# A change to a kernel

A Trainium2 kernel in Tile. Each change is traced through the code before it is run; then its result is given, and at the end why.

## The inputs

From the reference program:

~~~python
D_MODEL = 1024
BATCH = 1
SEQ = 256
DEPTH = 2
D_CONV = D_MODEL
D_HYENA = D_MODEL
N_BRANCHES = 2
CONV_WIDTH = 3
HYENA_ORDER = 2
N_DIRECTIONS = 2
POS_BANDS = 16
POS_EMB_DIM = 1 + 2 * POS_BANDS
FILTER_HIDDEN = 64
DECAY_TARGET = 1e-2
FAST_DECAY_PCT = 0.3
SLOW_DECAY_PCT = 1.5
PROJ_COLS = 3 * D_CONV + (HYENA_ORDER + 1) * D_HYENA + N_BRANCHES * D_MODEL
D_FF = 2816
N_EXPERTS = 8
TOP_K = 2
D_FF_EXPERT = 3584
N_DENSE = (DEPTH + 1) // 2
N_MOE = DEPTH // 2
DEEPNORM_ALPHA = (2 * DEPTH) ** 0.25
DEEPNORM_BETA = (8 * DEPTH) ** -0.25
LN_EPS = 1e-5
kernel_name = "hybrid_shortconv_hyena_moe_deepnorm_encoder"
_drawn_inputs = setup_inputs
def setup_inputs(seed: int = 0) -> dict:
    key = jax.random.key(seed)
    ks = iter(jax.random.split(key, 32))
    def nrm(shape, scale):
        return jax.random.normal(next(ks), shape, jnp.float32) * scale
    D = D_MODEL
    return {
        "x": nrm((BATCH, SEQ, D), 1.0),
        "ln_in_g": 1.0 + nrm((D,), 0.01),
        "ln_in_b": nrm((D,), 0.01),
        "w_in": nrm((DEPTH, D, PROJ_COLS), D ** -0.5),
        "conv_a_w": nrm((DEPTH, CONV_WIDTH, D_CONV), CONV_WIDTH ** -0.5),
        "conv_h_w": nrm((DEPTH, CONV_WIDTH, (HYENA_ORDER + 1) * D_HYENA), CONV_WIDTH ** -0.5),
        "conv_h_b": nrm((DEPTH, (HYENA_ORDER + 1) * D_HYENA), 0.01),
        "flt_w1": nrm((DEPTH, POS_EMB_DIM, FILTER_HIDDEN), POS_EMB_DIM ** -0.5),
        "flt_b1": nrm((DEPTH, FILTER_HIDDEN), 0.01),
        "flt_freq": 1.0 + nrm((DEPTH, FILTER_HIDDEN), 0.01),
        "flt_w2": nrm((DEPTH, FILTER_HIDDEN, FILTER_HIDDEN), FILTER_HIDDEN ** -0.5),
        "flt_b2": nrm((DEPTH, FILTER_HIDDEN), 0.01),
        "flt_w3": nrm((DEPTH, FILTER_HIDDEN, N_DIRECTIONS * D_HYENA), FILTER_HIDDEN ** -0.5),
        "hyena_bias": nrm((DEPTH, D_HYENA), 1.0),
        "w_a_out": nrm((DEPTH, D_CONV, D), D_CONV ** -0.5),
        "w_h_out": nrm((DEPTH, D_HYENA, D), D_HYENA ** -0.5),
        "w_o": nrm((DEPTH, D, D), DEEPNORM_BETA * D ** -0.5),
        "ln_mix_g": 1.0 + nrm((DEPTH, D), 0.01),
        "ln_mix_b": nrm((DEPTH, D), 0.01),
        "ffn_w1": nrm((N_DENSE, D, D_FF), D ** -0.5),
        "ffn_w3": nrm((N_DENSE, D, D_FF), D ** -0.5),
        "ffn_w2": nrm((N_DENSE, D_FF, D), DEEPNORM_BETA * D_FF ** -0.5),
        "moe_router": nrm((N_MOE, D, N_EXPERTS), D ** -0.5),
        "moe_w1": nrm((N_MOE, N_EXPERTS, D, D_FF_EXPERT), D ** -0.5),
        "moe_w3": nrm((N_MOE, N_EXPERTS, D, D_FF_EXPERT), D ** -0.5),
        "moe_w2": nrm((N_MOE, N_EXPERTS, D_FF_EXPERT, D), DEEPNORM_BETA * D_FF_EXPERT ** -0.5),
        "ln_ffn_g": 1.0 + nrm((DEPTH, D), 0.01),
        "ln_ffn_b": nrm((DEPTH, D), 0.01),
    }
def setup_inputs(seed=0):
    import zlib
    import numpy as np
    out = dict(_drawn_inputs(seed))
    spreads = {}
    factors = {'ln_in_g': 3.069,
     'ln_in_b': 3.227,
     'conv_h_b': 4.553,
     'flt_b1': 5.908,
     'flt_freq': 8.0,
     'flt_b2': 4.606,
     'ln_mix_g': 3.035,
     'ln_mix_b': 2.723,
     'ln_ffn_g': 3.389,
     'ln_ffn_b': 3.378}
    for name, (base, spread) in spreads.items():
        noise = np.random.default_rng([zlib.crc32(name.encode()), seed]).standard_normal(out[name].shape)
        drawn = base * np.exp(spread * noise) if base else spread * noise
        out[name] = __import__('jax').numpy.asarray(drawn.astype(out[name].dtype))
    for name, factor in factors.items():
        out[name] = (out[name] * factor).astype(out[name].dtype)
    return out
~~~

## The kernel

This version passes the check below. Parts that the changes do not touch are left out, as marked.

~~~python
import math
from contextlib import ExitStack
import numpy as np
import concourse.bass as bass
import concourse.tile as tile
from concourse import mybir
from concourse.bass import ds
F32 = mybir.dt.float32
F32R = mybir.dt.float32r
BF16 = mybir.dt.bfloat16
I32 = mybir.dt.int32
U32 = mybir.dt.uint32
AF = mybir.ActivationFunctionType
ALU = mybir.AluOpType
P = 128
S = 256
D = 1024
KT = D // P
DEPTH = 2
N_LN = 1 + 2 * DEPTH
NF = 22
NE = 8
NG = 7
NX = 2
NB = 7
NH = 6
HALF = 1024
CAP = 96
LEAN = {"ranks": (0, 1, 5, 2, 6, 3, 4, 7), "wide": (1, 2, 3, 4), "units": ((0,), (1, 2), (3, 4), (5,), (6, 7))}
FULL = {"ranks": (0, 6, 1, 2, 7, 3, 4, 5), "wide": (0, 1, 2, 3, 4, 5), "units": ((0,), (1, 2), (3, 4), (5,), (6,), (7,))}
ALPHA = (2 * DEPTH) ** 0.25
LN_EPS = 1e-5
MAGIC = 12582912.0
TWO_PI = 2.0 * math.pi
# ... lines 35 to 38 left out
PI_F = float(np.nextafter(np.float32(math.pi), np.float32(0)))
V_LN = 0
V_CAW = V_LN + N_LN * 2 * KT
V_CHW = V_CAW + DEPTH * 3 * 8
V_CHB = V_CHW + DEPTH * 3 * 24
V_BIAS = V_CHB + DEPTH * 24
V_RT = V_BIAS + DEPTH * 8
V_N = V_RT + KT * NE
A_ORDER = [(j, w) for j in range(4) for w in range(3)]
class Weights:
    def __init__(self, tc, nc, wt_pool, hl_pool, nbuf, ahead):
        self.nc, self.hlp = nc, hl_pool
        self.src, self.raw, self.parts = [], {}, {}
        self.nd = self.ns = self.nu = 0
        self.ahead = ahead
        self.tc, self.after = tc, ()
        self.ins = []
        self.halved = ()
        self.whole = None
        self.free = [(lambda: wt_pool.tile([P, 2048], F32, name="wt"), True)] * nbuf
    def extend(self, alloc, n, stays=True):
        new = [lambda t=alloc(): t for _ in range(n)]
        self.free = [(t, stays) for t in new] + self.free
        self.load()
        return new
    def fork(self):
        w = Weights(self.tc, self.nc, None, None, 0, 0)
        w.src, w.raw, w.free = self.src, dict(self.raw), list(self.free)
        w.nd, w.nu, w.whole, w.halved = self.nd, self.nu, self.whole, self.halved
        return w
    def add(self, ap):
        self.src.append(ap)
    def chunk(self, n):
        return self.src[n]() if callable(self.src[n]) else self.src[n]
# ... lines 73 to 86 left out
    def split(self, upto):
        ins = ()
        while self.ns < min(upto, 2 * (len(self.src) if self.whole is None else self.whole)):
# ... lines 90 to 92 left out
            hl = self.hlp.tile([P, 2, HALF], F32R, name="hl", tag="hl")
# ... lines 94 to 107 left out
        return ins
    def behind(self, back=0):
        st = ExitStack()
        for i in self.ins[-1 - back]:
            st.enter_context(self.tc.issue_after(i))
        return st
    def next(self, mixed=False):
        n = self.nu
        self.nu += 1
        def cols(o, w):
            h, o = 2 * n + o // HALF, o % HALF
            self.split((2 * n if mixed else h) + 1 + self.ahead)
            self.parts.pop(2 * n - 1, None)
            if not mixed:
                self.parts.pop(h - 1, None)
            return tuple(p[:, o:o + w] for p in self.parts[h])
        return cols
def whole(W):
    n = W.nu
    W.nu += 1
    W.load(n + 1)
    t, a = W.raw[n]
    def done():
        del W.raw[n]
        if a[1]:
            W.free.append(a)
        W.load()
    return t, done
def hilo(nc, hi, lo, src):
    a = nc.scalar.activation(hi, src, AF.Copy)
    v = nc.vector.tensor_tensor(out=lo, in0=src, in1=hi.bitcast(F32), op=ALU.subtract)
    return a.ins, v.ins
def mm3(nc, out, lhs, rhs, start, stop):
    (ah, al), (bh, bl) = lhs, rhs
    nc.tensor.matmul(out, ah, bh, start=start, stop=False)
    nc.tensor.matmul(out, ah, bl, start=False, stop=False)
    nc.tensor.matmul(out, al, bh, start=False, stop=stop)
def down_order(last):
    if last:
        return [(k, tt, hf) for tt in range(2) for hf in range(2) for k in range(2)]
    return [(k, tt, hf) for k in range(2) for tt in range(2) for hf in range(2)]
def groups(g):
    return [q for q in (2 * g, 2 * g + 1) if q < NG]
NS = (NG + 1) // 2
def add_moe(W, items, up, down):
    prev = None
    def downs(e, g):
        for c in range(2):
            for q in groups(g):
                W.add(down(e, 2 * q + c))
# ... lines 158 to 166 left out
def body(tc, nc, x, vec, rows, fg, winT, zT, fw1, fw2, fb, fw3, w_in, w_ao, w_ho, w_o, w13, w2,
# ... lines 168 to 170 left out
    consts = ctx.enter_context(tc.tile_pool(name="consts", bufs=1))
    hp = ctx.enter_context(tc.tile_pool(name="hp", bufs=1))
    small = ctx.enter_context(tc.tile_pool(name="small", bufs=4))
    psum = ctx.enter_context(tc.tile_pool(name="psum", bufs=1, space=bass.MemoryType.PSUM))
    def mm_bank(shape=(P, 2, 256)):
        t = psum.tile(list(shape), F32, name="mm", tag="mm", bufs=3)
        return t
    def acc_bank(shape=(P, 512)):
        t = psum.tile(list(shape), F32, name="acc", tag="acc", bufs=4)
        return t
    def tp_bank(shape=(P, 4, P)):
        t = psum.tile(list(shape), F32, name="tp", tag="tp", bufs=1)
        return t
    def warm(n, after=None):
        if not n:
            return
        t = mm_bank([P, 4, P])
        with ExitStack() as st:
            if after is not None:
                st.enter_context(tc.issue_after(after.ins))
            for _ in range(n):
                nc.tensor.matmul(t, ones_b, ones_b[:, None, :].to_broadcast([P, 4, P]), start=True, stop=True)
    dctx = ExitStack()
    wts = dctx.enter_context(tc.tile_pool(name="wts", bufs=3, side="right"))
    hls = dctx.enter_context(tc.tile_pool(name="hls", bufs=NH, side="right"))
    big = ctx.enter_context(tc.tile_pool(name="big", bufs=NB))
    mix = ExitStack()
    xp = mix.enter_context(tc.tile_pool(name="xp", bufs=1))
    tmp = mix.enter_context(tc.tile_pool(name="tmp", bufs=10))
    def big8(shape, dt=F32):
        t = big.tile(list(shape), dt, name="big", tag="big")
        return t
    def t2k(shape=(P, 2, 256), dt=F32):
        t = tmp.tile(list(shape), dt, name="t2k", tag="t2k")
        return t
    n_t = big8([P, 2, D])
    for tt in range(2):
        for hf in range(2):
            c = slice(hf * 512, (hf + 1) * 512)
            nc.sync.dma_start(n_t[:, tt, c], x[tt, :, c])
    vec_s = consts.tile([P, V_N], F32)
    id_s = consts.tile([P, P], F32)
    nc.sync.dma_start(id_s, cst[0])
    cst_s = consts.tile([P, 3, P], F32)
    tri_s, ones_s, iota_s = (cst_s[:, q] for q in range(3))
    zT_s = xp.tile([33, S], F32)
    fw1_s = xp.tile([33, DEPTH, 64], F32)
    fw2_s = xp.tile([64, DEPTH, P], F32)
    fb_s = xp.tile([P, DEPTH, 3], F32)
    tri_b = consts.tile([P, P], BF16)
    ones_b = consts.tile([P, P], BF16)
    mhalf = consts.tile([P, 2], F32)
    nc.vector.memset(ones_b, 1.0)
    nc.vector.memset(mhalf, -0.5)
    def ln_g(i):
        return vec_s[:, V_LN + i * 2 * KT:V_LN + i * 2 * KT + KT]
    def ln_b(i):
        return vec_s[:, V_LN + i * 2 * KT + KT:V_LN + (i + 1) * 2 * KT]
    def vcol(base, i):
        return vec_s[:, base + i:base + i + 1]
    W = Weights(tc, nc, wts, hls, 3, NH - 1)
# ... lines 232 to 253 left out
    W.whole = len(W.src)
    m_items = [(e, g) for e in range(NE) for g in range(NS)]
    order = {}
    def of_rank(t, e, *q):
        if e == 0:
            return t[(0, *q)]
        return lambda: t[(ds(order[order["plan"]["ranks"][e]], 1), *q)].rearrange("o p f -> (o p) f")
    add_moe(W, m_items, lambda e, g, c: of_rank(m13, e, g, c), lambda e, c: of_rank(m2, e, c))
    W.halved = (0, len(W.src) - 1)
# ... lines 263 to 269 left out
    ff = xp.tile([P, 2, 4, P], F32R)
    gg = xp.tile([P, 4, 2, P], F32R)
    fl = xp.tile([P, S], F32R)
# ... lines 273 to 275 left out
    def sin_of(ps, l):
        b, which, n = ps[1], ps[2], ps[3]
        a = t2k([n, 256])
        nc.vector.tensor_scalar(out=a, in0=ps[0], scalar1=fb_s[:n, l, which:which + 1],
                                scalar2=fb_s[:n, l, 1:2], op0=ALU.add, op1=ALU.mult)
        q = t2k([n, 256])
        nc.vector.tensor_scalar(out=q, in0=a, scalar1=1.0 / TWO_PI, scalar2=MAGIC, op0=ALU.mult, op1=ALU.add)
        nc.vector.tensor_scalar(out=q, in0=q, scalar1=-MAGIC, scalar2=None, op0=ALU.add)
        for c in (C1, C2, C3):
            nc.vector.scalar_tensor_tensor(out=a, in0=q, scalar=-c, in1=a, op0=ALU.mult, op1=ALU.add)
        last["sin"] = nc.vector.tensor_scalar(out=a, in0=a, scalar1=-PI_F, scalar2=PI_F, op0=ALU.max, op1=ALU.min)
        last["sina"] = nc.scalar.activation(b, a, AF.Sin)
    kern = {}
    def flt_bank(l, shape=(P, 2, 256)):
        return acc_bank(shape) if l == 0 else mm_bank(shape)
    def flt_h(l, which):
# ... lines 292 to 298 left out
        ps = flt_bank(l, [n, S])
        nc.tensor.matmul(ps, lhs, rhs, start=True, stop=True)
        t = xp.tile([n, S], F32, name="fh", tag="fh")
# ... lines 302 to 304 left out
        else:
            fs[l] = xp.tile([P, S], F32R, name="fr", tag="fr"), fl
            nc.scalar.activation(fs[l][0], t, AF.Copy)
            nc.vector.tensor_tensor(out=fl[:64], in0=t[:64], in1=fs[l][0][:64].bitcast(F32), op=ALU.subtract)
    def flt_load(l, ct):
        if ct < 8:
            wn = tmp.tile([P, S], F32, name="wn", tag="wn", bufs=3)
            nc.sync.dma_start(wn, winT[ct])
            w3 = tmp.tile([P, 2, P], F32, name="w3", tag="w3", bufs=2)
            nc.sync.dma_start(w3, fw3[l, ct])
            fs[l, "w", ct] = wn, w3
    def flt_w(l, ct):
        if (l, "w", ct) in fs:
            wn, w3 = fs.pop((l, "w", ct))
            wr = tmp.tile([P, 2, P], F32R, name="wr", tag="wr", bufs=2)
            with tc.issue_after(last["sina"].ins):
                nc.scalar.activation(wr, w3, AF.Copy)
            nc.vector.tensor_tensor(out=wr[64:], in0=w3[64:], in1=wr[64:].bitcast(F32), op=ALU.subtract)
            fs[l, "p", ct] = wn, wr
            flt_load(l, ct + 2)
    def flt_c(l, ct):
        flt_w(l, ct)
        wn, wr = fs.pop((l, "p", ct))
        ps = flt_bank(l)
# ... lines 329 to 335 left out
        ss = small.tile([P, 2], F32, name="ss", tag="ss")
# ... lines 337 to 339 left out
        rn = small.tile([P, 2], F32, name="rn", tag="rn")
# ... lines 341 to 348 left out
    def flt_t(l, ct):
        q = ct // 2
        if ct % 2 == 0:
            fs[l, "k", q] = big8([P, 2, 2, 2, 256], F32R)
        kq = fs[l, "k", q]
        sd = fs.pop((l, "sd", ct))
        tb = acc_bank([P, 2, 2, P]) if l == 0 else tp_bank([P, 2, 2, P])
        for s in range(2):
            for pt in range(2):
                nc.tensor.transpose(tb[:, s, pt], sd[:, s, pt::2], id_s)
        c = slice((ct % 2) * P, (ct % 2 + 1) * P)
        hilo(nc, kq[:, 0, :, :, c], kq[:, 1, :, :, c], tb)
# ... lines 361 to 379 left out
            def combine(re=re, a=a, b=b):
                nc.vector.tensor_tensor(out=kk[:, re, 0, c], in0=b, in1=a, op=ALU.add)
                nc.vector.tensor_tensor(out=kk[:, re, 1, c], in0=a, in1=b, op=ALU.subtract)
# ... lines 383 to 388 left out
    def fill():
        if steps:
            for f, *a in steps.pop(0):
                f(*a)
    h_t = hp.tile([P, 2, D], F32, name="h_t", tag="h_t")
    last = {}
    def stats(t, tt):
        st = small.tile([P, 2, 6], F32, name="st", tag="st")
        for hf in range(2):
            nc.vector.bn_stats(out=st[:, hf], in_=t[:, tt, hf * 512:(hf + 1) * 512])
        mv = small.tile([P, 2], F32, name="mv", tag="mv")
        nc.vector.bn_aggr(out=mv, in_=st)
        rs = small.tile([P, 1], F32, name="rs", tag="rs")
        nc.vector.tensor_scalar(out=rs, in0=mv[:, 1:2], scalar1=LN_EPS, scalar2=None, op0=ALU.add)
        last["pow"] = nc.gpsimd.tensor_tensor(out=rs, in0=rs, in1=mhalf[:, 0:1], op=ALU.pow)
        return mv, rs
    def norm(t, tt):
        mv, rs = stats(t, tt)
        for hf in range(2):
            c = slice(hf * 512, (hf + 1) * 512)
            last["norm"] = nc.vector.tensor_scalar(out=t[:, tt, c], in0=t[:, tt, c], scalar1=mv[:, 0:1], scalar2=rs,
                                                   op0=ALU.subtract, op1=ALU.mult)
    gb = {}
    def load_gb(i):
        t = big8([P, 2, D])
        src = rows[i]
        with tc.issue_after(last["pow"].ins):
            nc.gpsimd.dma_start(t, bass.AP(tensor=src.tensor, offset=src.offset, ap=[[0, P], [D, 2], [1, D]]))
        gb[i] = t
    def h_from_n(i, n, behind):
        g = gb.pop(i)
        with tc.issue_after(behind):
            go = nc.vector.memset(h_t[:, :, 0:1], 0.0)
        with tc.issue_after(go.ins):
            for tt in range(2):
                nc.gpsimd.tensor_tensor(out=h_t[:, tt], in0=n[:, tt], in1=g[:, 0], op=ALU.mult)
                nc.gpsimd.tensor_tensor(out=h_t[:, tt], in0=h_t[:, tt], in1=g[:, 1], op=ALU.add)
    def to_T(i, n, want_parts=True):
        xf = big8([P, KT, S])
        xh = xl = None
        if want_parts:
            xh = hp.tile([P, KT, S], F32R, name="xh", tag="xh")
            xl = hp.tile([P, KT, S], F32R, name="xl", tag="xl")
        tbs = [acc_bank([P, 2, 2, P]) for _ in range(4)]
        for tt in range(2):
            for kp in range(4):
                for k in range(2):
                    kk = 2 * kp + k
                    ins = nc.tensor.transpose(tbs[kp][:, k, tt], n[:, tt, kk * P:(kk + 1) * P], id_s)
            warm((8, 10 if want_parts else 2)[tt], ins)
        for kp in range(4):
            tb = tbs[kp]
            k0 = 2 * kp
            for k in range(2):
                kk = k0 + k
                g, b = ln_g(i)[:, kk:kk + 1], ln_b(i)[:, kk:kk + 1]
                if kp % 2:
                    ev = nc.vector.tensor_scalar(out=xf[:, kk], in0=tb[:, k], scalar1=g, scalar2=b, op0=ALU.mult,
                                                 op1=ALU.add)
                else:
                    ea = nc.scalar.activation(xf[:, kk], tb[:, k], AF.Identity, bias=b, scale=g)
            if want_parts:
                W.after = hilo(nc, xh[:, k0:k0 + 2], xl[:, k0:k0 + 2], xf[:, k0:k0 + 2])
                last["xl"] = W.after[1]
        if not want_parts:
            W.after = ea.ins, ev.ins
        return xf, xh, xl
    def residual(banks):
        r = big8([P, 2, D])
        for tt in range(2):
            for hf in range(2):
                c = slice(hf * 512, (hf + 1) * 512)
                nc.vector.scalar_tensor_tensor(out=r[:, tt, c], in0=h_t[:, tt, c], scalar=ALPHA,
                                               in1=banks[tt][hf], op0=ALU.mult, op1=ALU.add)
            norm(r, tt)
        return r
    def proj(parts, xs):
        xh, xl = xs
        ps = mm_bank()
        for pt in range(2):
            for k in range(KT):
                mm3(nc, ps[:, pt], parts(pt * D + k * P, P), (xh(k), xl(k)), k == 0, k == KT - 1)
        return ps
    def conv_taps(o, src, wbase, pt):
        last["conv"] = nc.vector.scalar_tensor_tensor(out=o[:, pt, 1:], in0=src[:, pt, :S - 1], scalar=vcol(wbase, 3 * pt),
                                       in1=o[:, pt, 1:], op0=ALU.mult, op1=ALU.add)
        nc.vector.scalar_tensor_tensor(out=o[:, pt, :S - 1], in0=src[:, pt, 1:], scalar=vcol(wbase, 3 * pt + 2),
                                       in1=o[:, pt, :S - 1], op0=ALU.mult, op1=ALU.add)
    def conv_h(ps, o, l, ct):
        wb = V_CHW + l * 72 + ct * 3
        for pt in range(2):
            nc.scalar.activation(o[:, pt], ps[:, pt], AF.Identity, bias=vcol(V_CHB, l * 24 + ct + pt),
                                 scale=vcol(wb, 3 * pt + 1))
            conv_taps(o, ps, wb, pt)
    def g_parts(a):
        gh = xp.tile([P, 256], F32R, name="gh", tag="gh", bufs=4)
        gl = xp.tile([P, 256], F32R, name="gl", tag="gl", bufs=4)
        hilo(nc, gh, gl, a)
        return gh, gl
    def mixer(l, xh, xl, n):
        xs = (lambda k: xh[:, k], lambda k: xl[:, k])
        def fill0():
            if l == 0:
                fill()
        z = big8([P, KT, S])
        zp = {}
        def z_parts(j):
            tb = tp_bank([P, 2, 2, P])
            for tt in range(2):
                for c in range(2):
                    nc.tensor.transpose(tb[:, tt, c], z[:, 2 * j + c, tt::2], id_s)
            src = tb.rearrange("p t c q -> p t (c q)")
            half = j // 2
            if j % 2 == 0:
                zp[half] = big8([P, 2, 2, 512], F32R)
            cs = slice((j % 2) * 256, (j % 2 + 1) * 256)
            hilo(nc, zp[half][:, 0, :, cs], zp[half][:, 1, :, cs], src)
        for j in range(4):
            ps = proj(W.next(), xs)
            if l == 0 and j == 2:
                with W.behind():
                    hilo(nc, ff[:, 0], ff[:, 1], fg_raw[:, 0])
                    hilo(nc, gg[:, :, 0], gg[:, :, 1], fg_raw[:, 1])
            v = t2k()
            conv_h(ps, v, l, 2 * j)
            fill0()
            ps = proj(W.next(), xs)
            x1 = t2k()
            conv_h(ps, x1, l, 8 + 2 * j)
            nc.gpsimd.tensor_tensor(out=z[:, 2 * j:2 * j + 2], in0=v, in1=x1, op=ALU.mult)
            if j:
                z_parts(j - 1)
            if j == 2 - l:
                h_from_n(2 * l, n, last["conv"].ins)
            fill0()
        x0 = big8([P, KT, S])
        def x0_chunk(j):
            ps = proj(W.next(), xs)
            conv_h(ps, x0[:, 2 * j:2 * j + 2], l, 16 + 2 * j)
        sp = {}
        def dft_a(half):
            zz = zp[half]
            u = []
            for q in range(4):
                a = acc_bank()
                mm3(nc, a, (ff[:, 0, q], ff[:, 1, q]), (zz[:, 0, q // 2], zz[:, 1, q // 2]), True, True)
                u.append(a)
            sums, diffs = [], []
# ... lines 537 to 545 left out
        def dft_b(half, q):
            kk = kern[l, half]
            xr, xi = sp[half][q]
            a = t2k([P, 512])
            b = t2k([P, 512])
            nc.vector.tensor_tensor(out=a, in0=xr, in1=kk[:, 0, q], op=ALU.mult)
            nc.vector.tensor_tensor(out=b, in0=xi, in1=kk[:, 1, q], op=ALU.mult)
            nc.vector.tensor_tensor(out=xr, in0=xr, in1=kk[:, 1, q], op=ALU.mult)
            nc.vector.tensor_tensor(out=xi, in0=xi, in1=kk[:, 0, q], op=ALU.mult)
            nc.gpsimd.tensor_tensor(out=a, in0=a, in1=b, op=ALU.subtract)
            nc.gpsimd.tensor_tensor(out=xr, in0=xr, in1=xi, op=ALU.add)
            sp[half][q] = a, xr
        def dft_c(half):
            yh = big8([P, 4, 512], F32R)
            yl = big8([P, 4, 512], F32R)
            for re in range(2):
                a, b = (sp[half][q][re] for q in range(2))
                c = t2k([P, 512])
                nc.gpsimd.tensor_tensor(out=c, in0=a, in1=b, op=ALU.add)
                nc.gpsimd.tensor_tensor(out=a, in0=a, in1=b, op=ALU.subtract)
                hilo(nc, yh[:, re], yl[:, re], c)
                hilo(nc, yh[:, 2 + re], yl[:, 2 + re], a)
            sp[half] = yh, yl
# ... lines 569 to 595 left out
        def a_chunk(j, which, st):
            ps = proj(W.next(), xs)
            wb = V_CAW + l * 24 + 2 * j * 3
            if which == 0:
                st["c"] = t2k()
                nc.scalar.activation(st["c"], ps, AF.Copy)
            elif which == 1:
                c = st["c"]
                nc.vector.tensor_tensor(out=c, in0=ps, in1=c, op=ALU.mult)
                o = t2k()
                st["o"] = o
                for pt in range(2):
                    nc.scalar.activation(o[:, pt], c[:, pt], AF.Copy, scale=vcol(wb, 3 * pt + 1))
                    conv_taps(o, c, wb, pt)
            else:
                o = st["o"]
                nc.vector.tensor_tensor(out=o, in0=ps, in1=o, op=ALU.mult)
                if j % 2 == 0:
                    yah[j // 2] = big8([P, 2, 4, S], F32R)
                q = 2 * (j % 2)
                hilo(nc, yah[j // 2][:, 0, q:q + 2], yah[j // 2][:, 1, q:q + 2], o)
        sts = [{} for _ in range(4)]
        chunks = [(x0_chunk, j) for j in range(4)] + [(a_chunk, j, w, sts[j]) for j, w in A_ORDER]
        o = 4 if l == 0 else 1
        after = {1: [(z_parts, 3)]}
        for q, ev in enumerate(([(dft_a, 0)], [(dft_b, 0, 0)], [(dft_b, 0, 1)], [(dft_a, 1), (dft_c, 0)], [(dft_b, 1, 0)],
                                [(dft_b, 1, 1), (idft, 0)], [], [(dft_c, 1)], [], [], [], [(idft, 1)])):
            after[o + q] = after.get(o + q, []) + ev
        for q, (f, *a) in enumerate(chunks):
            f(*a)
            fill0()
            for g, *b in after.get(q, ()):
                g(*b)
        yas = (lambda k: yah[k // 4][:, 0, k % 4], lambda k: yah[k // 4][:, 1, k % 4])
        yhs = (lambda k: yhalf[k // 4][:, 0, k % 4], lambda k: yhalf[k // 4][:, 1, k % 4])
        acc = [[acc_bank() for _ in range(2)] for _ in range(2)]
        def wo(j, m):
            w = W.next(j == 3)
            for k, tt, hf in down_order(j == 3):
                ts = slice(tt * P, (tt + 1) * P)
                mm3(nc, acc[tt][hf], (m[k][0][:, ts], m[k][1][:, ts]),
                    w(k * D + hf * 512, 512), j == 0 and k == 0, j == 3 and k == 1)
        prev = None
        if l == 0:
            with W.behind():
                nc.scalar.activation(tri_b, tri_s, AF.Copy)
            steps.extend([[(flt_h, 1, 0)], [], [(flt_h, 1, 1)], [], [(flt_c, 1, 0)], [(flt_c, 1, 1)]]
                         + [[(flt_t, 1, c - 2), (flt_c, 1, c)] for c in (2, 3)] + [[(flt_t, 1, 2)], [(flt_t, 1, 3), (flt_w, 1, 5)]])
# ... lines 644 to 664 left out
        return acc
    def ffn(xh, xl, n):
        acc = [[acc_bank() for _ in range(2)] for _ in range(2)]
        g = {}
        def up(f):
            w = W.next()
            ps = mm_bank()
            for s in range(2):
                for k in range(KT):
                    mm3(nc, ps[:, s], w(s * D + k * P, P), (xh[:, k], xl[:, k]), k == 0, k == KT - 1)
            a = t2k([P, 256])
            nc.scalar.activation(a, ps[:, 0], AF.Silu)
            last["gate"] = nc.vector.tensor_tensor(out=a, in0=ps[:, 1], in1=a, op=ALU.mult)
            g[f] = g_parts(a)
        def down(i):
            w = W.next(i == NF // 2 - 1)
            gs = g.pop(2 * i), g.pop(2 * i + 1)
            for k, tt, hf in down_order(i == NF // 2 - 1):
                ts = slice(tt * P, (tt + 1) * P)
                mm3(nc, acc[tt][hf], (gs[k][0][:, ts], gs[k][1][:, ts]),
                    w(k * D + hf * 512, 512), i == 0 and k == 0, i == NF // 2 - 1 and k == 1)
# ... lines 686 to 695 left out
    def dump(name, t):
        if name in dbg:
            nc.sync.dma_start(dbg[name], t)
    warm(20)
    for tt in range(2):
        norm(n_t, tt)
    W.after = (last["norm"].ins,)
    W.split(1)
    xf, xh, xl = to_T(0, n_t)
# ... lines 705 to 707 left out
    W.after = (last["sin"].ins,)
# ... lines 709 to 715 left out
    for l in range(DEPTH):
        acc = mixer(l, xh, xl, n_t)
        li += 1
        if l == 1:
            mix.close()
            wts2 = dctx.enter_context(tc.tile_pool(name="wts2", bufs=NX, side="right"))
            W.extend(lambda: wts2.tile([P, 2048], F32, name="wt"), NX)
            W.parts.clear()
            W.extend(lambda: hls.tile([P, 2048], F32, name="wt", tag="hl"), NH)
# ... lines 725 to 756 left out
    def rt(shape, name, dt=F32):
        t = hp.tile(list(shape), dt, name=name, tag=name)
        return t
# ... lines 760 to 770 left out
    hx = hp.tile([P, 2, D], F32, name="xh", tag="xh")
    def turn_back(tt, hf):
        b = acc_bank([P, 4, P])
        for k in range(4):
            nc.tensor.transpose(b[:, k], xf[:, 4 * hf + k, tt * P:(tt + 1) * P], id_s)
        return b.rearrange("p k c -> p (k c)")
    def h_half(tt, hf, bank):
        c = slice(hf * 512, (hf + 1) * 512)
        if tt:
            return nc.vector.tensor_copy(hx[:, tt, c], bank)
        return nc.scalar.activation(hx[:, tt, c], bank, AF.Copy)
    lge = mm_bank([NE, S])
    def logits(hf):
        for k in (4 * hf, 4 * hf + 2, 4 * hf + 1, 4 * hf + 3):
            ins = nc.tensor.matmul(lge, vec_s[:, V_RT + k * NE:V_RT + (k + 1) * NE], xf[:, k], start=k == 0,
                                   stop=k == KT - 1)
        return ins
# ... lines 788 to 792 left out
        for tt in range(2):
            h_half(tt, 0, back[tt])
    ins = logits(1)
    lgs = consts.tile([NE, S], F32, name="lgs", tag="lgs")
# ... lines 797 to 800 left out
        for tt in range(2):
# ... lines 802 to 806 left out
    for tt in range(2):
# ... lines 808 to 810 left out
    for tt in range(2):
# ... lines 812 to 823 left out
    def moe_pools(stack):
        return {"mo": stack.enter_context(tc.tile_pool(name="mo", bufs=1))}
    def one_hot(pools, cols):
        g = pools["mo"].tile([P, 2, sum(n for _, n in cols)], F32, name="oneh", tag="oneh")
        o = 0
        for col, n in cols:
            for tt in range(2):
                last["oneh"] = nc.vector.tensor_scalar(out=g[:, tt, o:o + n], in0=iota_s[:, :n], scalar1=col(tt), scalar2=None,
                                                       op0=ALU.is_equal)
            o += n
        return g
    def gather(xe, g, half):
        n = g.shape[-1]
        for c in range(2):
            ps = acc_bank([P, 2, n])
            k = 4 * half + 2 * c
            for q in range(2):
                for tt in range(2):
                    nc.tensor.matmul(ps[:, q], hx[:, tt, (k + q) * P:(k + q + 1) * P], g[:, tt], start=tt == 0, stop=tt == 1)
            if c:
                last["xv"] = nc.vector.tensor_copy(xe[:, k:k + 2], ps)
            else:
                last["xa"] = nc.scalar.activation(xe[:, k:k + 2], ps, AF.Copy)
    def new_xe(pools, g):
        return pools["mo"].tile([P, KT, g.shape[-1]], F32, name="xe", tag="xe", bufs=2)
    def slots_T(pools, g):
        n = g.shape[-1]
        tb = tp_bank([P, 2, P])
        for tt in range(2):
            nc.tensor.transpose(tb[:n, tt], g[:, tt], id_s)
        t = pools["mo"].tile([P, 2, P], F32R, name="gt", tag="gt", bufs=2)
        nc.scalar.activation(t[:n], tb[:n], AF.Copy)
        if n > 64:
            nc.scalar.activation(t[CAP:], tb[64:CAP], AF.Copy)
        return t
    def moe_run(pools, W, items, get_x, get_gt, comb_col, hook, wide=lambda e: True):
        mo = pools["mo"]
        pend = None
        ybank = {}
        ydone = []
        def up_proj(e, xe, g):
            gs = groups(g)
            n = 256 * len(gs)
            banks = [mm_bank([P, 512]) for _ in range(2 + wide(e))]
            for kh in range(2):
                ch = [[whole(W) for _ in gs] for _ in range(2)]
                def cols(w, b, q4):
                    t, o = (ch[w][b][0], 0) if len(gs) == 2 else (ch[w][0][0], b * n)
                    return t[:, q4 * 512 + o:q4 * 512 + o + n]
                for q4 in range(4):
                    k = 4 * kh + q4
                    for r in range(len(banks)):
                        for q in range(4):
                            w, b, sg = (r, q // 2, q % 2) if r < 2 else (q // 2, q % 2, 2)
                            nc.tensor.matmul(banks[r][32 * q:32 * q + 32, :n], xe[:, k, 32 * sg:32 * sg + 32], cols(w, b, q4),
                                             start=k == 0, stop=k == KT - 1, tile_position=(0, 32 * q))
                for c in ch:
                    for _, done in c:
                        done()
            return banks, n
        def gate(banks, n):
            a = mo.tile([P, 512], F32, name="act", tag="act", bufs=2)
            nc.scalar.activation(a[:, :n], banks[0][:, :n], AF.Silu)
            nc.vector.tensor_tensor(out=a[:, :n], in0=banks[1][:, :n], in1=a[:, :n], op=ALU.mult)
            if len(banks) < 3:
                return a, None
            b = mo.tile([P, 512], F32, name="act2", tag="act2", bufs=2)
            nc.scalar.activation(b[64:, :n], banks[2][:64, :n], AF.Silu)
            nc.vector.tensor_tensor(out=b[64:, :n], in0=banks[2][64:, :n], in1=b[64:, :n], op=ALU.mult)
            return a, b
        def turn(a, n):
            a, b = a
            m = n // P
            at = mo.tile([P, 4, P], F32, name="at", tag="at", bufs=2)
# ... lines 898 to 903 left out
            bt = mo.tile([P, 4, 64], F32, name="bt", tag="bt", bufs=2)
# ... lines 905 to 909 left out
        def down_proj(e, g, ats, m, between=None):
            at, bt = ats
            if g == 0:
                ybank[e] = acc_bank(), acc_bank() if wide(e) else None
            ya, yb = ybank[e]
            f = 0
            for c in range(len(groups(g))):
                ch = [whole(W) for _ in range(2)]
                for h in range(2):
                    first, stops = g == 0 and f == 0, g == NS - 1 and f == m - 1
                    for b in range(2):
                        for q in range(4):
                            db, sg = q // 2, q % 2
                            nc.tensor.matmul(ya[32 * q:32 * q + 32], at[:, f, 64 * b + 32 * sg:64 * b + 32 * sg + 32],
                                             ch[b][0][:, h * D + db * 512:h * D + (db + 1) * 512], start=first and b == 0,
                                             stop=stops and b == 1, tile_position=(0, 32 * q))
                    for q in range(4 if wide(e) else 0):
                        db, b = q // 2, q % 2
                        nc.tensor.matmul(yb[32 * q:32 * q + 32], bt[:, f, 32 * b:32 * b + 32],
                                         ch[b][0][:, h * D + db * 512:h * D + (db + 1) * 512], start=first, stop=stops,
                                         tile_position=(0, 32 * q))
                    f += 1
                for _, done in ch:
                    done()
                if c == 0 and between is not None:
                    between()
            if g == NS - 1:
                ya, yb = ybank.pop(e)
                rows = P if wide(e) else 64
                y = mo.tile([P, 2, 512], F32, name="y", tag="y")
                for db in range(2):
                    c = slice(64 * db, 64 * db + 64)
                    nc.scalar.activation(y[:64, db], ya[c], AF.Copy)
                    if wide(e):
                        nc.vector.tensor_copy(y[64:, db], yb[c])
                yp = hp.tile([P, 2, 2, 512], F32R, name="xl", tag="xl")
                for db in range(2):
                    hilo(nc, yp[:rows, 0, db], yp[:rows, 1, db], y[:rows, db])
                ydone.append((e, rows, yp[:rows, 0], yp[:rows, 1]))
        def scatter():
            while ydone:
                e, rows, yh, yl = ydone.pop()
                gt = get_gt(e)
                for tt in range(2):
                    for hf in range(2):
                        c = slice(hf * 512, (hf + 1) * 512)
                        ps = mm_bank([P, 512])
                        nc.tensor.matmul(ps, gt[:rows, tt], yh[:, hf], start=True, stop=False)
                        nc.tensor.matmul(ps, gt[:rows, tt], yl[:, hf], start=False, stop=True)
                        nc.vector.scalar_tensor_tensor(out=h_t[:, tt, c], in0=ps, scalar=comb_col(tt, e),
                                                       in1=h_t[:, tt, c], op0=ALU.mult, op1=ALU.add)
        for e, g in items:
            ends = (e, g) == items[-1]
            banks, n = up_proj(e, get_x(e), g)
            a = gate(banks, n)
            at = []
            if pend is not None:
                down_proj(*pend, (lambda: at.append(turn(a, n))) if ends else None)
            if not at:
                at.append(turn(a, n))
            if g == 1:
                scatter()
            pend = (e, g, at[0], n // P)
            hook(e, g)
        down_proj(*pend)
        scatter()
    mctx = ExitStack()
    first = {"mo": mctx.enter_context(tc.tile_pool(name="mo0", bufs=1))}
    def mt(shape, name, dt=F32, pool=first):
        return pool["mo"].tile(list(shape), dt, name=name, tag=name)
    g0 = one_hot(first, [(lambda tt: posm[:, tt, 0:1], CAP)])
    with tc.issue_after(last["oneh"].ins), tc.issue_after(cp.ins):
        for tt in range(2):
            ins = h_half(tt, 1, back[tt])
    x0 = big8([P, KT, S])[:, :, :CAP]
    gbf = big8([P, 2, D])
    cnt = mt([P, NE], "cnt")
    nc.vector.tensor_copy(cnt, rk[:, 2])
    keys = mt([P, NE], "keys")
    nc.vector.scalar_tensor_tensor(out=keys, in0=cnt, scalar=float(NE), in1=iota_s[:, :NE], op0=ALU.mult, op1=ALU.subtract)
    nc.vector.memset(keys[:, 0:1], float(2 * NE * S))
    vs = mt([P, NE], "vs")
    ix = mt([P, NE], "ix", U32)
    nc.vector.max(out=vs, in_=keys)
    def without(name, n, keep0):
        cap = mt([P, NE], f"cap{name}")
        nc.vector.tensor_scalar(out=cap, in0=keys, scalar1=vs[:, n:n + 1], scalar2=float(CAP - 64), op0=ALU.is_ge, op1=ALU.mult)
        if not keep0:
            nc.vector.memset(cap[:, 0:1], 0.0)
        rest = mt([P, NE], f"rest{name}")
        nc.vector.scalar_tensor_tensor(out=rest, in0=cnt, scalar=-64.0, in1=cap, op0=ALU.add, op1=ALU.subtract)
        cmax, cmi = mt([P, 1], f"cmax{name}"), mt([P, 1], f"cmi{name}", I32)
        nc.vector.reduce_max(out=cmax, in_=rest, axis=mybir.AxisListType.X)
        nc.vector.tensor_scalar(out=cmax, in0=cmax, scalar1=0.0, scalar2=None, op0=ALU.max)
        nc.vector.tensor_copy(cmi, cmax)
        return cap, nc.values_load(cmi[0:1, 0:1], min_val=0, max_val=S)
    lost = without("l", 4, False)[1]
    nc.vector.max_index(out=ix, in_max=vs, in_values=keys)
    gather(x0, g0, 0)
    gather(x0, g0, 1)
    for r, v in enumerate(nc.values_load_multi_w_load_instructions(ix[0:1], engines=[mybir.EngineType.SP], min_val=0,
                                                                   max_val=NE - 1)[1]):
        order[r] = v
    def experts(plan, W, pools):
        ranks, units = plan["ranks"], plan["units"]
        order["plan"] = plan
        oneh, xes, gts, hot = {}, {}, {}, {}
        posm_r, comb_r = mt([P, 2, NE], "posm_r", pool=pools), mt([P, 2, NE], "comb_r", pool=pools)
        def wide(e):
            return ranks[e] in plan["wide"]
        def slots(e):
            return CAP if wide(e) else 64
        def unit_of(e):
            return next(u for u in units if e in u)
        def hand_out(u, g, x):
            o = 0
            for e in u:
                oneh[e], xes[e] = g[:, :, o:o + slots(e)], x[:, :, o:o + slots(e)]
                o += slots(e)
        def hook(e, g):
            if e == 0 and g == 1:
                for tt in range(2):
                    nc.gpsimd.tensor_scalar(out=h_t[:, tt], in0=hx[:, tt], scalar1=ALPHA, scalar2=None, op0=ALU.mult)
            if e == NE - 2 and g == 0:
                src = rows[N_LN - 1]
                nc.gpsimd.dma_start(gbf, bass.AP(tensor=src.tensor, offset=src.offset, ap=[[0, P], [D, 2], [1, D]]))
            if g == 1:
                gts[e] = slots_T(pools, oneh.pop(e))
            if e == NE - 1 or g not in (1, 2) or unit_of(e) == unit_of(e + 1):
                return
            u = unit_of(e + 1)
            if g == 1:
                hot[u] = one_hot(pools, [(lambda tt, r=ranks[q]: posm_r[:, tt, r:r + 1], slots(q)) for q in u])
            else:
                x = new_xe(pools, hot[u])
                for half in range(2):
                    gather(x, hot[u], half)
                hand_out(u, hot.pop(u), x)
        hand_out(units[0], g0, x0)
        nc.vector.tensor_tensor(out=ew[:, :, 1], in0=v8[:, :, 1], in1=v8[:, :, 0], op=ALU.subtract)
        nc.gpsimd.tensor_tensor(out=ew[:, :, 1], in0=eb, in1=ew[:, :, 1], op=ALU.pow)
        nc.gpsimd.tensor_scalar(out=ew[:, :, 0], in0=ew[:, :, 1], scalar1=1.0, scalar2=None, op0=ALU.add)
        nc.vector.reciprocal(ew[:, :, 0], ew[:, :, 0])
        nc.vector.tensor_tensor(out=ew[:, :, 1], in0=ew[:, :, 1], in1=ew[:, :, 0], op=ALU.mult)
        for tt in range(2):
            nc.vector.tensor_scalar(out=comb[:, tt], in0=oh[:, tt, 0], scalar1=ew[:, tt, 0:1], scalar2=None, op0=ALU.mult)
            nc.vector.scalar_tensor_tensor(out=comb[:, tt], in0=oh[:, tt, 1], scalar=ew[:, tt, 1:2], in1=comb[:, tt],
                                           op0=ALU.mult, op1=ALU.add)
        perm, pick = mt([P, NE, NE], "perm", pool=pools), mt([P, NE, NE], "pick", pool=pools)
        nc.vector.tensor_tensor(out=perm, in0=vs[:, :, None].to_broadcast([P, NE, NE]),
                                in1=keys[:, None, :].to_broadcast([P, NE, NE]), op=ALU.is_equal)
        for src, dst in ((posm, posm_r), (comb, comb_r)):
            for tt in range(2):
                nc.vector.tensor_tensor(out=pick, in0=perm, in1=src[:, tt, None, :].to_broadcast([P, NE, NE]), op=ALU.mult)
                nc.vector.reduce_sum(out=dst[:, tt], in_=pick, axis=mybir.AxisListType.X)
        moe_run(pools, W, m_items, lambda e: xes[e], lambda e: gts.pop(e),
                lambda tt, e: comb_r[:, tt, ranks[e]:ranks[e] + 1], hook, wide)
    def over(pools, bufs, cap, begin):
        with ExitStack() as octx:
            opos = octx.enter_context(tc.tile_pool(name="opos", bufs=1))
            cols = [opos.tile([P, 2, NE], F32, name=f"rot{q}") for q in range(2)]
            for tt in range(2):
                nc.vector.scalar_tensor_tensor(out=cols[0][:, tt], in0=posm[:, tt], scalar=-64.0 - float(begin), in1=cap,
                                               op0=ALU.add, op1=ALU.subtract)
            nc.vector.tensor_copy(cols[1], comb)
            with tc.For_i(0, NE, 1) as ei:
                OW = Weights(tc, nc, None, None, 0, 0)
                OW.whole, OW.free = 0, list(bufs)
                items = [(0, g) for g in range(NS)]
                add_moe(OW, items, lambda e, g, c: m13[ds(ei, 1), g, c].rearrange("o p f -> (o p) f"),
                        lambda e, c: m2[ds(ei, 1), c].rearrange("o p f -> (o p) f"))
                g1 = one_hot(pools, [(lambda tt: cols[0][:, tt, 0:1], CAP)])
                xe1 = new_xe(pools, g1)
                for half in range(2):
                    gather(xe1, g1, half)
                gt1 = slots_T(pools, g1)
                moe_run(pools, OW, items, lambda e: xe1, lambda e: gt1,
                        lambda tt, e: cols[1][:, tt, 0:1], lambda e, g: None)
                for t in cols:
                    r = opos.tile([P, 2, NE], F32, name="rot", tag="rot")
                    nc.vector.tensor_copy(r, t)
                    nc.vector.tensor_copy(t[:, :, :NE - 1], r[:, :, 1:])
    with tc.If(lost < 1) as plan:
        with ExitStack() as pctx:
            experts(LEAN, W.fork(), moe_pools(pctx))
    with plan.Else():
        with ExitStack() as pctx:
            pools = moe_pools(pctx)
            W1 = W.fork()
            experts(FULL, W1, pools)
            cap, count = without("f", 5, True)
            with tc.If(count > 0):
                over(pools, W1.free, cap, 0)
                with tc.If(count > CAP):
                    over(pools, W1.free, cap, CAP)
    dctx.close()
    st = [stats(h_t, tt) for tt in range(2)]
    for tt in range(2):
        mv, rs = st[tt]
        for hf in range(2):
            c = slice(hf * 512, (hf + 1) * 512)
            nc.vector.scalar_tensor_tensor(out=h_t[:, tt, c], in0=h_t[:, tt, c], scalar=mv[:, 0:1], in1=gbf[:, 0, c],
                                           op0=ALU.subtract, op1=ALU.mult)
            nc.vector.scalar_tensor_tensor(out=h_t[:, tt, c], in0=h_t[:, tt, c], scalar=rs, in1=gbf[:, 1, c],
                                           op0=ALU.mult, op1=ALU.add)
            nc.sync.dma_start(out[tt, :, c], h_t[:, tt, c])
    mctx.close()
    ctx.close()
_ARGS = ["x", "vec", "rows", "fg", "winT", "zT", "fw1", "fw2", "fb", "fw3", "w_in", "w_ao", "w_ho", "w_o",
         "w13", "w2", "m13", "m2", "cst"]
def _constants():
    f32 = np.float32
# ... lines 1122 to 1137 left out
    return {"zT": z.T.copy(), "winT": win.T.reshape(8, P, S).copy(), "fg": fg.astype(f32),
            "cst": np.stack([np.eye(P), np.triu(np.ones((P, P)), 1), np.ones((P, P)),
                             np.tile(np.arange(P), (P, 1))]).astype(f32)}
# ... lines 1141 to 1143 left out
    def cols(v, k):
        return v.reshape(-1, k, P).transpose(2, 0, 1).reshape(P, -1)
# ... lines 1146 to 1172 left out
def kernel(**inputs):
# ... lines 1174 to 1178 left out
    for name in _ARGS:
        v = lay[name]
        arrays[f"in_{name}_dram"] = v
        args[name] = nc.dram_tensor(f"in_{name}_dram", v.shape, mybir.dt.from_np(v.dtype),
                                    kind="ExternalInput").ap()
    args["out"] = nc.dram_tensor("out_0_dram", (2, P, D), F32, kind="ExternalOutput").ap()
# ... lines 1185 to 1189 left out
~~~

## The check

Each version is built for the chip and then run in the instruction-level simulator with its race detector on. The run must end, and the outputs must be finite and agree with the reference within bounds. A version can fail by a data race, a semaphore race, a deadlock, NaN or inf, wrong values, a read of memory that it has not written, or a refusal by the build. The simulator fills memory that was never written with NaN and refuses most reads of bytes that still belong to an earlier tile. Tile gives a tile its slot at its first write; tiles of one tag take their slots in the order in which the code first writes them, while other ready work may be reordered; a deadlock over slots is found when the kernel is built.

## Change 1, to the kernel above

~~~diff
--- before.py
+++ after.py
@@ -415,12 +415,12 @@
         with tc.issue_after(last["pow"].ins):
             nc.gpsimd.dma_start(t, bass.AP(tensor=src.tensor, offset=src.offset, ap=[[0, P], [D, 2], [1, D]]))
         gb[i] = t
-    def h_from_n(i, n, behind):
-        g = gb.pop(i)
+    def h_from_n(i, n, behind, tts=(0, 1)):
+        g = gb.pop(i) if 1 in tts else gb[i]
         with tc.issue_after(behind):
-            go = nc.vector.memset(h_t[:, :, 0:1], 0.0)
+            go = nc.vector.memset(h_t[:, tts[0]:tts[-1] + 1, 0:1], 0.0)
         with tc.issue_after(go.ins):
-            for tt in range(2):
+            for tt in tts:
                 nc.gpsimd.tensor_tensor(out=h_t[:, tt], in0=n[:, tt], in1=g[:, 0], op=ALU.mult)
                 nc.gpsimd.tensor_tensor(out=h_t[:, tt], in0=h_t[:, tt], in1=g[:, 1], op=ALU.add)
     def to_T(i, n, want_parts=True):
@@ -518,7 +518,7 @@
             nc.gpsimd.tensor_tensor(out=z[:, 2 * j:2 * j + 2], in0=v, in1=x1, op=ALU.mult)
             if j:
                 z_parts(j - 1)
-            if j == 2 - l:
+            if l == 1 and j == 1:
                 h_from_n(2 * l, n, last["conv"].ins)
             fill0()
         x0 = big8([P, KT, S])
@@ -609,7 +609,7 @@
                     conv_taps(o, c, wb, pt)
             else:
                 o = st["o"]
-                nc.vector.tensor_tensor(out=o, in0=ps, in1=o, op=ALU.mult)
+                last["ac"] = nc.vector.tensor_tensor(out=o, in0=ps, in1=o, op=ALU.mult)
                 if j % 2 == 0:
                     yah[j // 2] = big8([P, 2, 4, S], F32R)
                 q = 2 * (j % 2)
@@ -626,6 +626,8 @@
             fill0()
             for g, *b in after.get(q, ()):
                 g(*b)
+            if l == 0 and q in (3, 7):
+                h_from_n(0, n, last["conv" if q == 3 else "ac"].ins, (q // 4,))
         yas = (lambda k: yah[k // 4][:, 0, k % 4], lambda k: yah[k // 4][:, 1, k % 4])
         yhs = (lambda k: yhalf[k // 4][:, 0, k % 4], lambda k: yhalf[k // 4][:, 1, k % 4])
         acc = [[acc_bank() for _ in range(2)] for _ in range(2)]
@@ -856,7 +858,7 @@
         if n > 64:
             nc.scalar.activation(t[CAP:], tb[64:CAP], AF.Copy)
         return t
-    def moe_run(pools, W, items, get_x, get_gt, comb_col, hook, wide=lambda e: True):
+    def moe_run(pools, W, items, get_x, get_gt, comb_col, hook, wide=lambda e: True, end=None):
         mo = pools["mo"]
         pend = None
         ybank = {}
@@ -936,17 +938,14 @@
             if g == NS - 1:
                 ya, yb = ybank.pop(e)
                 rows = P if wide(e) else 64
-                y = mo.tile([P, 2, 512], F32, name="y", tag="y")
+                yp = hp.tile([P, 2, 2, 512], F32R, name="xl", tag="xl")
                 for db in range(2):
                     c = slice(64 * db, 64 * db + 64)
-                    nc.scalar.activation(y[:64, db], ya[c], AF.Copy)
+                    hilo(nc, yp[:64, 0, db], yp[:64, 1, db], ya[c])
                     if wide(e):
-                        nc.vector.tensor_copy(y[64:, db], yb[c])
-                yp = hp.tile([P, 2, 2, 512], F32R, name="xl", tag="xl")
-                for db in range(2):
-                    hilo(nc, yp[:rows, 0, db], yp[:rows, 1, db], y[:rows, db])
+                        hilo(nc, yp[64:, 0, db], yp[64:, 1, db], yb[c])
                 ydone.append((e, rows, yp[:rows, 0], yp[:rows, 1]))
-        def scatter():
+        def scatter(end=None):
             while ydone:
                 e, rows, yh, yl = ydone.pop()
                 gt = get_gt(e)
@@ -958,6 +957,8 @@
                         nc.tensor.matmul(ps, gt[:rows, tt], yl[:, hf], start=False, stop=True)
                         nc.vector.scalar_tensor_tensor(out=h_t[:, tt, c], in0=ps, scalar=comb_col(tt, e),
                                                        in1=h_t[:, tt, c], op0=ALU.mult, op1=ALU.add)
+                    if end is not None and not ydone:
+                        end(tt)
         for e, g in items:
             ends = (e, g) == items[-1]
             banks, n = up_proj(e, get_x(e), g)
@@ -972,7 +973,7 @@
             pend = (e, g, at[0], n // P)
             hook(e, g)
         down_proj(*pend)
-        scatter()
+        scatter(end)
     mctx = ExitStack()
     first = {"mo": mctx.enter_context(tc.tile_pool(name="mo0", bufs=1))}
     def mt(shape, name, dt=F32, pool=first):
@@ -1010,7 +1011,7 @@
     for r, v in enumerate(nc.values_load_multi_w_load_instructions(ix[0:1], engines=[mybir.EngineType.SP], min_val=0,
                                                                    max_val=NE - 1)[1]):
         order[r] = v
-    def experts(plan, W, pools):
+    def experts(plan, W, pools, end=None):
         ranks, units = plan["ranks"], plan["units"]
         order["plan"] = plan
         oneh, xes, gts, hot = {}, {}, {}, {}
@@ -1063,7 +1064,7 @@
                 nc.vector.tensor_tensor(out=pick, in0=perm, in1=src[:, tt, None, :].to_broadcast([P, NE, NE]), op=ALU.mult)
                 nc.vector.reduce_sum(out=dst[:, tt], in_=pick, axis=mybir.AxisListType.X)
         moe_run(pools, W, m_items, lambda e: xes[e], lambda e: gts.pop(e),
-                lambda tt, e: comb_r[:, tt, ranks[e]:ranks[e] + 1], hook, wide)
+                lambda tt, e: comb_r[:, tt, ranks[e]:ranks[e] + 1], hook, wide, end)
     def over(pools, bufs, cap, begin):
         with ExitStack() as octx:
             opos = octx.enter_context(tc.tile_pool(name="opos", bufs=1))
@@ -1089,9 +1090,18 @@
                     r = opos.tile([P, 2, NE], F32, name="rot", tag="rot")
                     nc.vector.tensor_copy(r, t)
                     nc.vector.tensor_copy(t[:, :, :NE - 1], r[:, :, 1:])
+    def last_norm(tt):
+        mv, rs = stats(h_t, tt)
+        for hf in range(2):
+            c = slice(hf * 512, (hf + 1) * 512)
+            nc.vector.scalar_tensor_tensor(out=h_t[:, tt, c], in0=h_t[:, tt, c], scalar=mv[:, 0:1], in1=gbf[:, 0, c],
+                                           op0=ALU.subtract, op1=ALU.mult)
+            nc.vector.scalar_tensor_tensor(out=h_t[:, tt, c], in0=h_t[:, tt, c], scalar=rs, in1=gbf[:, 1, c],
+                                           op0=ALU.mult, op1=ALU.add)
+            nc.sync.dma_start(out[tt, :, c], h_t[:, tt, c])
     with tc.If(lost < 1) as plan:
         with ExitStack() as pctx:
-            experts(LEAN, W.fork(), moe_pools(pctx))
+            experts(LEAN, W.fork(), moe_pools(pctx), last_norm)
     with plan.Else():
         with ExitStack() as pctx:
             pools = moe_pools(pctx)
@@ -1102,17 +1112,9 @@
                 over(pools, W1.free, cap, 0)
                 with tc.If(count > CAP):
                     over(pools, W1.free, cap, CAP)
+            for tt in range(2):
+                last_norm(tt)
     dctx.close()
-    st = [stats(h_t, tt) for tt in range(2)]
-    for tt in range(2):
-        mv, rs = st[tt]
-        for hf in range(2):
-            c = slice(hf * 512, (hf + 1) * 512)
-            nc.vector.scalar_tensor_tensor(out=h_t[:, tt, c], in0=h_t[:, tt, c], scalar=mv[:, 0:1], in1=gbf[:, 0, c],
-                                           op0=ALU.subtract, op1=ALU.mult)
-            nc.vector.scalar_tensor_tensor(out=h_t[:, tt, c], in0=h_t[:, tt, c], scalar=rs, in1=gbf[:, 1, c],
-                                           op0=ALU.mult, op1=ALU.add)
-            nc.sync.dma_start(out[tt, :, c], h_t[:, tt, c])
     mctx.close()
     ctx.close()
 _ARGS = ["x", "vec", "rows", "fg", "winT", "zT", "fw1", "fw2", "fb", "fw3", "w_in", "w_ao", "w_ho", "w_o",
~~~

### Trace

**Step 1. Hunks in order.**
- `h_from_n` gains `tts`. It reads `gb[i]`, pops it only when 1 is in `tts`, and touches `h_t` one half at a time.
- The first mixer loop now calls it only for `l == 1, j == 1`. The old condition `j == 2 - l` also fired at `l == 0, j == 2`.
- `last["ac"]` names the DVE product of `a_chunk`.
- For `l == 0` the chunk loop calls it after chunk 3 (tt 0) and after chunk 7 (tt 1). Tag `big` (NB = 7) is affected through `n_t` and the `gb` tile.
- `moe_run`, `scatter` and `experts` gain `end`.
- `down_proj` drops tile `y`; `hilo` reads `ya`/`yb` in PSUM directly and writes `yp` (hp tag `xl`).
- `last_norm` replaces the tail. It runs in the last scatter of the LEAN branch, or at the end of the Else branch.

**Step 2. Are the values of `h_t` still right?** At q = 3, `q // 4` is 0, so `tts = (0,)`, `g = gb[0]`, and the memset covers `h_t[:, 0:1, 0:1]`. At q = 7, `tts = (1,)`, `gb.pop(0)` runs, and the memset covers `h_t[:, 1:2, 0:1]`. Each half gets its memset, multiply and add once. `last["ac"]` is first set at chunk 6: chunks 0 to 3 are x0, and chunks 4, 5, 6 are `A_ORDER` (0,0), (0,1), (0,2). It exists at q = 7. `residual` reads `h_t` later. The values hold.

**Step 3. Is `hilo` from PSUM legal?** For db = 1, ACT reads `ya[64:128]` and writes `yp[:64, 0, 1]`. DVE then takes in0 from PSUM at partition 64 and in1 from SBUF at partition 0, which is one PSUM tensor and one SBUF tensor. The Trainium skill allows a VectorE instruction at most one PSUM tensor input, and its quadrant rule concerns two SBUF inputs. For the wide half, in1 and out both start at 64. The output is 4-byte SBUF. ACT and DVE share a bank but DVE needs ACT's `hi`, and Tile serializes the same bank. Legal.

**Step 4. Is `yp` whole before scatter?** A wide expert has rows 0–63 and 64–127 written for both db. A narrow one has `rows = 64`, and only `[:64]` is written and read. The previous `yp` is consumed by the scatter at g = 1, before the next `yp` at g = 3. Nothing unwritten is read.

**Step 5. Does `end` fire once per tt, after all additions?** The final `scatter(end)` holds one entry, the last expert, since earlier ones are drained at g = 1. `ydone.pop()` precedes the test, so `not ydone` is true, and `last_norm(0)` follows both hf updates of tt 0. The tt 1 updates touch another half. `gbf` is loaded by `hook` at e = 6, g = 0 in the same branch. In Else, `last_norm` follows `over`. The pool `small` is open in both. This closes by `if end is not None and not ydone`.

**Step 6. Which `big` slots are now held for layer 0?** Formerly `n_t` and the `gb[0]` tile had their last read in `h_from_n` at j = 2. Now the last read waits for `last["ac"]` of chunk 6. Across the intervening code the printed allocations and holds are:
- `n_t` and `gb[0]`: held until chunk 6's product.
- `z`: held at least to `z_parts(3)`, q = 1. Whether `idft` also reads it is left out; `vcol(V_BIAS, ...)` and the hyena form suggest it.
- `zp[0]`: from j = 1 until `dft_a(0)` at q = 4.
- `zp[1]`: from `z_parts(2)` at j = 3 until `dft_a(1)` at q = 7.
- `x0`: from chunk 0 until the inverse transform.
- `kern[0, 0]`: read by `dft_b(0, ·)` at q = 5, 6.

If `z` is kept, that is seven, all of NB. The filter also makes `kq` tiles: `fs[l, "k", q] = big8(...)` for q = 0..3, two of them behind each kernel half. The passing version had five of these seven and two slots for `kq`.

**Step 7. Can a blocked `kq` be rescued by reordering?** A later reader of `n_t` may be scheduled ahead of a blocked write, if it is ready. It needs `ac`, so take the path to chunk 6. For layer 0, `flt_t` does `tb = acc_bank(...)`, transposes, then `hilo` into `kq`. With no big slot, that `tb` stays held. `dft_a(0)` at q = 4 allocates four `acc` tiles, and the tag has four slots, so if all four must be live at once it cannot take its fourth bank while `tb` is held. Then `zp[0]` is not released. Its sums and diffs presumably take `t2k` tiles (the lines are left out). The `o = t2k()` of chunk 5 is first written after those in code order, so it waits too, and then chunk 6's product never runs. `n_t` and `gb` are then never freed: a cycle.

**Step 8. Could the blocked tile be `x0` instead?** If seven others are live at chunk 0, `conv_h` cannot write `x0`. Projections fill the three `mm` banks and stop. Chunks 4 to 6 need later `mm` tiles, so `ac` is again out of reach. Either order leads to the same cycle.

**Step 9. Does a filter step allocate `kq` in that window?** The layer 0 step list is left out. `fill0` runs eight times in the first loop and once per chunk. `kern[0, 1]` is read at q = 8, so all eight `flt_t` calls must come by the fill of chunk 8, the 17th fill. The 13th is at q = 4. For `kq[2]` to come only after `dft_a(0)`, four remaining fills would have to carry tiles 4 to 7 and their transforms. The start `o = 4` against 1 for layer 1 also indicates filter work running into the chunk loop. An early finish of `kq` would relieve it; that cannot be read.

**Step 10. Is the later end of the window worse?** `yah[0]` (chunk 6) and `yh`, `yl` (q = 7) also need slots. By then `ac` precedes them, and the `h_t` operations are ready and need no big slot, so they can pass ahead. No cycle arises from these.

**Step 11. Weighing.** The MoE and tail edits close on their printed lines. The risk is the longer life of `n_t` and `gb[0]` in a seven-slot tag: two slots are pinned until a product that lies behind `x0`, `dft_a(0)` and the filter's tiles. The deciding step list is unseen, but the count leaves no room. The forecast is a slot deadlock found at the build, with passing as the alternative if the filter's tiles fall outside the window.

Verdict before the run: it deadlocks (chance of passing: 40 in 100).

### Result

The version deadlocked.

~~~text
DeadlockException: Deadlock detected!
Tile w3_2805 (needed by I-2806, InstDMACopy from kernel.py::314) is waiting for a slot of tag 'w3' (without tag= or offset=, a tile's tag is its name) of pool 'tmp' (bufs=2); all of that tag's slots are held by w3_2464, w3_2468.
Tile big_1161 (needed by I-1167, InstActivation from kernel.py::137) is waiting for a slot of tag 'big' (without tag= or offset=, a tile's tag is its name) of pool 'big' (bufs=7); all of that tag's slots are held by big_1005, big_249, big_251, big_542, big_82, big_945, big_982.
Tile wn_2815 (needed by I-2816, InstDMACopy from kernel.py::312) is waiting for a slot of tag 'wn' (without tag= or offset=, a tile's tag is its name) of pool 'tmp' (bufs=3); all of that tag's slots are held by wn_2462, wn_2466, wn_2803.
Tile mm_1662 (needed by I-1668, InstMatmult from kernel.py::142) is waiting for a slot of tag 'mm' (without tag= or offset=, a tile's tag is its name) of pool 'psum' (bufs=3); all of that tag's slots are held by mm_1406, mm_1498, mm_1593.
Tile hl_1692 (needed by I-1693, InstActivation from kernel.py::137) is waiting for a slot of tag 'hl' (without tag= or offset=, a tile's tag is its name) of pool 'hls' (bufs=6); all of that tag's slots are held by hl_1436, hl_1499, hl_1528, hl_1594, hl_1623, hl_1663.
Tile wt_1770 (needed by I-1771, InstDMACopy from kernel.py::84) is waiting for a slot of tag 'wt' (without tag= or offset=, a tile's tag is its name) of pool 'wts' (bufs=3); all of that tag's slots are held by wt_1502, wt_1597, wt_1666.
If the tiles on a line above must be live at the same time, raise bufs= for their tag or give some of them another tag.
  line 1187, in kernel: with tile.TileContext(nc) as tc:
~~~

## Trying a fix

Steps 6 to 8 found it: `big_1161`, activated at I-1167 by `hilo`, fits `kq` in `flt_t`; all seven slots are held, likely `n_t` as `big_82` among them. The `ac` anchor at q = 7 must move before `x0`; the first loop's convolutions need no new `big` tile.

~~~diff
--- before.py
+++ after.py
@@ -521,4 +521,6 @@
             if l == 1 and j == 1:
                 h_from_n(2 * l, n, last["conv"].ins)
+            if l == 0 and j > 1:
+                h_from_n(0, n, last["conv"].ins, (j - 2,))
             fill0()
         x0 = big8([P, KT, S])
@@ -610,5 +612,5 @@
             else:
                 o = st["o"]
-                last["ac"] = nc.vector.tensor_tensor(out=o, in0=ps, in1=o, op=ALU.mult)
+                nc.vector.tensor_tensor(out=o, in0=ps, in1=o, op=ALU.mult)
                 if j % 2 == 0:
                     yah[j // 2] = big8([P, 2, 4, S], F32R)
@@ -627,6 +629,4 @@
             for g, *b in after.get(q, ()):
                 g(*b)
-            if l == 0 and q in (3, 7):
-                h_from_n(0, n, last["conv" if q == 3 else "ac"].ins, (q // 4,))
         yas = (lambda k: yah[k // 4][:, 0, k % 4], lambda k: yah[k // 4][:, 1, k % 4])
         yhs = (lambda k: yhalf[k // 4][:, 0, k % 4], lambda k: yhalf[k // 4][:, 1, k % 4])
~~~

The halves now follow the convolutions of j = 2 and j = 3, which write `t2k` tiles, so `n_t` and `gb[0]` can be freed while `kq` or `x0` waits. No `t2k` waiter appears in the message. The second half still frees both tiles one j later than in the passing version, so unseen filter lines could close another cycle. Passing is more likely than not. Chance of passing: 80 in 100.

The patched version passed the check.

The run confirms that releasing `n_t` and `gb[0]` by j = 3 cures the slot deadlock; the patched version was not run on a chip. It gives up layer 0's placement inside the chunk loop but keeps the two halves apart. That `big_82` is `n_t` and `big_1161` a `kq` remains a reading of numbers, and the pass does not show it. The tail and PSUM `hilo` edits passed together with the rest.

## Why change 1 failed

The rule comes from the message and the code: a slot returns only after its tile's last reader, and here that reader was ordered behind work that needs a slot of the same tag. Before the change, `if j == 2 - l:` placed both halves behind a convolution of the first loop. That convolution writes a `t2k` tile, so the last readers of `n_t` and `gb[0]` waited for no product of the chunk loop and could run while a `big` tile was blocked. In change 1 the first half waited for the convolution of chunk 3, which writes `x0`, itself a `big` tile. The second half waited for the product of chunk 6, which reads the `o` of chunk 5, a `t2k` tile first written after the earlier `t2k` tiles in code order, the filter's among them.

On a chip. The build stops while the instructions are being ordered, so no program exists and nothing reaches a chip.

The trace in hindsight. The forecast of a slot deadlock was right, and the patched version's pass bears out the pinned pair of steps 6 to 8. The message lists no `acc` wait, so step 7's chain through `dft_a(0)` and "cannot take its fourth bank" is not shown, and neither is which chain stops chunk 6. Step 8's claim that chunks 4 to 6 need later `mm` tiles holds by the code, since `a_chunk` calls `proj`, and the message shows all three `mm` banks held; it does not say which chunks hold them. The blocked tile is first written by the `hilo` activation, not by `conv_h`'s, which rules out `x0` as the tile named. Step 9 rested on the left-out step list, and step 6 partly on left-out `idft` lines. The message does not say which tiles the seven holders are, so step 6's list of seven is not confirmed. The result settles that a `big` tile first written by `hilo` finds no slot under the later placement; the step of the filter that asks for it, if it is a `kq`, is not printed.

To carry over. When a change moves the last reader of a tile later and orders it behind another instruction, count the slots of that tile's tag up to the new point, and check whether the instruction it waits for itself needs a slot from that tag or banks held by work that does.
